# A change to a kernel

A Trainium2 kernel in raw Bass. Each change is traced through the code before it is run; then its result is given, and at the end why.

## The inputs

From the reference program:

~~~python
D_MODEL = 1024
BATCH = 1
SEQ = 128
DEPTH = 2
DEC_BATCH = 1
DEC_SEQ = 256
PAST_LEN = 128
GRID_W = 64
N_EVEN = (DEPTH + 1) // 2
N_ODD = DEPTH // 2
D_A = D_MODEL // 2
D_B = D_MODEL - D_A
A_HEADS = 4
A_DK = D_A // A_HEADS
A_DV = D_A // A_HEADS
B_HEADS = 8
B_DH = D_B // B_HEADS
NA_ROWS = 8
NA_COLS = 16
CHUNK = 32
Q_BLOCK = 128
CONV_W = 3
D_FF = ((8 * D_MODEL // 3 + 127) // 128) * 128
N_MOD = 9
AB_IN = 5 * D_A + 3 * D_B
EPS = 1e-6
LB_MAX = 1.0 - 1e-4
kernel_name = "hybrid_hgrn2_natten_shortconv_diffusion_step"
_drawn_inputs = setup_inputs
def setup_inputs(seed: int = 0) -> dict:
    key = jax.random.key(seed)
    ks = jax.random.split(key, 24)
    D = D_MODEL
    def nrm(k, shape, s):
        return jax.random.normal(k, shape, jnp.float32) * s
    return {
        'x_prompt': nrm(ks[0], (BATCH, SEQ, D), 1.0),
        'x_sample': nrm(ks[1], (DEC_BATCH, DEC_SEQ, D), 1.0),
        'c': nrm(ks[2], (DEC_BATCH, D), 1.0),
        'state_hgrn': nrm(ks[3], (DEC_BATCH, N_EVEN, 2, A_HEADS, A_DK, A_DV), 0.5),
        'cache_k': nrm(ks[4], (DEC_BATCH, N_EVEN, B_HEADS, PAST_LEN, B_DH), 1.0),
        'cache_v': nrm(ks[5], (DEC_BATCH, N_EVEN, B_HEADS, PAST_LEN, B_DH), 1.0),
        'c_ctx': nrm(ks[6], (D,), 1.0),
        'mod_w': nrm(ks[7], (DEPTH, D, N_MOD * D), D ** -0.5),
        'mod_b': nrm(ks[8], (DEPTH, N_MOD * D), 0.02),
        'norm_pre': 1.0 + nrm(ks[9], (DEPTH, 3, D), 0.02),
        'norm_post': 1.0 + nrm(ks[10], (DEPTH, 3, D), 0.02),
        'ffn_w_in': nrm(ks[11], (DEPTH, 2, D, 2 * D_FF), D ** -0.5),
        'ffn_w_out': nrm(ks[12], (DEPTH, 2, D_FF, D), D_FF ** -0.5),
        'ab_w_in': nrm(ks[13], (N_EVEN, D, AB_IN), D ** -0.5),
        'ab_w_out': nrm(ks[14], (N_EVEN, D_A + D_B, D), (D_A + D_B) ** -0.5),
        'a_lb': nrm(ks[15], (N_EVEN, 2, D_A), 1.0),
        'a_gnorm': 1.0 + nrm(ks[16], (N_EVEN, A_DV), 0.02),
        'b_rpb': nrm(ks[17], (N_EVEN, B_HEADS, 2 * NA_ROWS - 1, 2 * NA_COLS - 1), 0.1),
        'cv_w_in': nrm(ks[18], (N_ODD, D, 3 * D), D ** -0.5),
        'cv_conv': nrm(ks[19], (N_ODD, CONV_W, D), CONV_W ** -0.5),
        'cv_w_out': nrm(ks[20], (N_ODD, D, D), D ** -0.5),
    }
def setup_inputs(seed=0):
    import zlib
    import numpy as np
    out = dict(_drawn_inputs(seed))
    spreads = {}
    factors = {'norm_post': 2.95, 'a_gnorm': 4.979, 'b_rpb': 5.025}
    for name, (base, spread) in spreads.items():
        noise = np.random.default_rng([zlib.crc32(name.encode()), seed]).standard_normal(out[name].shape)
        drawn = base * np.exp(spread * noise) if base else spread * noise
        out[name] = __import__('jax').numpy.asarray(drawn.astype(out[name].dtype))
    for name, factor in factors.items():
        out[name] = (out[name] * factor).astype(out[name].dtype)
    return out
~~~

## The kernel

This version passes the check below. Parts that the changes do not touch are left out, as marked.

~~~python
from contextlib import ExitStack
import numpy as np
import concourse.bass as bass
from concourse import mybir
P = 128
D_MODEL, SEQ, DEC_SEQ, DEPTH = 1024, 128, 256, 2
NT = SEQ + DEC_SEQ
GROUPS = ((0, SEQ), (SEQ, NT))
KD = D_MODEL // P
D_FF = 2816
KF = D_FF // P
D_A = D_MODEL // 2
HEADS_A, HEADS_B, DH = 4, 8, 64
# ... lines 14 to 16 left out
TOKS = NT // P
# ... lines 18 to 34 left out
PAR_MOD, PAR_PRE, PAR_POST, PAR_CONV, PAR_LB, PAR_GN, PAR_COND = 0, 144, 192, 240, 264, 272, 273
PAR_ROWS = 289
SUBLAYERS = (("ffn", 0), ("even", 0), ("ffn", 1), ("ffn", 2), ("odd", 0), ("ffn", 3))
# ... lines 38 to 63 left out
def constants():
# ... lines 65 to 74 left out
    order = np.concatenate([np.arange(64)[::-1], 64 + np.arange(64)[::-1]])
    return np.eye(P, dtype=np.float32), masks, window[order]
def ring_order():
    def run(st, a, b):
        return [(st, n) for n in range(a, b)]
    order = run("mod0", 0, 2) + run("in0", 0, 2) + run("mod0", 2, 8)
# ... lines 81 to 87 left out
        elif s in SUMMED:
# ... lines 89 to 109 left out
def plan():
    stages, freed, place, split, mod, summed = {}, [], {}, 0, 0, 0
    for st, n in ring_order():
        if st not in stages:
            stages[st] = dict(m=split, q=mod)
        place[st, n] = len(freed)
        if st in SUMMED.values():
# ... lines 117 to 124 left out
    for st in stages:
        stages[st]["n"] = sum(1 for at in place if at[0] == st)
    return stages, freed, place
def trunk(nc, x_prompt, x_sample, c, state_hgrn, cache_k, cache_v, c_ctx, mod_w, mod_b, norm_pre, norm_post,
# ... lines 129 to 131 left out
    stages, freed, place = plan()
    ctx = ExitStack()
    with ctx:
        def sb(name, shape, dt=F32):
            return ctx.enter_context(nc.sbuf_tensor(name, shape, dt))
        def sem(name):
            return ctx.enter_context(nc.semaphore(name))
        X = sb("X", [P, KD, NT])
# ... lines 140 to 142 left out
        TT = sb("TT", [P, 4, NT])
        SQ = sb("SQ", [P, 2, NT])
# ... lines 145 to 147 left out
        SUMS = sb("SUMS", [P, 3 * NT])
        ACC, ROOT, RSTD = (SUMS[:, i * NT:(i + 1) * NT] for i in range(3))
        IDENT = sb("IDENT", [P, P])
        ONES = sb("ONES", [P, P])
        LMASK = sb("LMASK", [P, LEVELS * P], I32)[:, 0:INNER * BLK].rearrange("p (l t) -> p l t", l=INNER)
        WINDOW = sb("WINDOW", [P, GRID_W])
        PAR = sb("PAR", [P, NT])
# ... lines 155 to 158 left out
        CA = sb("CA", [P, 6, KD, 2])
        CC = sb("CC", [P, 6, KD, 2])
        LBT = sb("LBT", [P, 4, 8])
        SMALL = sb("SMALL", [P, 3, 4])
        STAT = sb("STAT", [P, 8, TOKS])
        EPSC = sb("EPSC", [P, 16])[:, 0:1]
# ... lines 165 to 167 left out
        HH = sb("HH", [P, KD, NT], F32R)
# ... lines 169 to 194 left out
        BQ, BK, BV = mix(0, 4, NT), mix(W15, 4, NT), mix(2 * W15, TOKS, 512)
# ... lines 196 to 202 left out
        QF, KFW, FF, FB, KBW, V, G = (mix(AT0 + i * W15, 4, NT) for i in range(7))
# ... lines 204 to 215 left out
        U = mix(2 * KD * PADDED, 2, PADDED)
        Y = mix((2 * KD + 2) * PADDED, PADDED)
        OUTC = mix((2 * KD + 3) * PADDED + 1, KD, NT)
        XS = mix(0, TOKS, D_MODEL)
        XSQ = mix(TOKS * D_MODEL, TOKS, D_MODEL)
# ... lines 221 to 227 stand in the diff
        half_ready = sem("half_ready")
        half_used = sem("half_used")
# ... lines 230 to 234 left out
        coef_ready = sem("coef_ready")
# ... lines 236 to 242 stand in the diff
        const_set, fold_set = sem("const_set"), sem("fold_set")
        x_set = sem("x_set")
        x_summed = sem("x_summed")
# ... lines 246 to 252 left out
        h_scaled = sem("h_scaled")
        h_full = sem("h_full")
        h_hi = sem("h_hi")
        h_ready = sem("h_ready")
# ... lines 257 to 276 left out
        cat_hi, cat_ready = sem("cat_hi"), sem("cat_ready")
# ... lines 278 to 281 left out
        lvl_mm, lvl_out, lvl_q, lvl_k, lvl_t = (sem(n) for n in ("lvl_mm", "lvl_out", "lvl_q", "lvl_k", "lvl_t"))
# ... lines 283 to 289 stand in the diff
        def ring_at(st, j):
# ... lines 291 to 312 left out
        def split_act(e, st, jj, nk, i=0):
            yield_b = []
            p, uses = ring_at(st, jj)
            for b in range(2):
                def half(b=b, H=2 * stages[st]["m"] + half_of(st, jj, b)):
                    if b == 0:
                        e.wait_ge(raw_landed[p], (i + uses + 1) * 16)
                    e.wait_ge(half_used, i * 12 + (H + 1))
                    e.activation(WH[:, H % 4, 0:nk, :], RAW[:, p, 0:nk, b * P:(b + 1) * P],
                                 ACT.Copy).then_inc(half_hi, 1)
                yield_b.append(half)
            return yield_b
        def split_dve(e, st, jj, nk, i=0):
            out = []
            p, _ = ring_at(st, jj)
            for b in range(2):
                def half(b=b, H=2 * stages[st]["m"] + half_of(st, jj, b)):
                    k = H % 4
                    e.wait_ge(half_hi, i * 12 + (H + 1))
                    e.tensor_tensor(WL[:, k, 0:nk, :], RAW[:, p, 0:nk, b * P:(b + 1) * P],
                                    WH[:, k, 0:nk, :].bitcast(F32), ALU.subtract).then_inc(half_ready, 1)
                out.append(half)
            return out
# ... lines 336 to 350 left out
        def pe_half(e, st, jj, xh, xl, nk, out, first, last, i=0, steps=None):
            H = 2 * stages[st]["m"] + jj
# ... lines 353 to 360 left out
        def pe_four(e, st, outs, order, high_ready, ready, tail):
            H = 2 * stages[st]["m"]
            kh = [(H + b) % 4 for b in range(4)]
            for kk in order[:len(order) - tail]:
                first = kk == order[0]
                high_ready(kk)
                for b in range(4):
                    if first:
                        e.wait_ge(half_hi, H + b + 1)
                    e.matmul(outs[b], WH[:, kh[b], kk, :], HH[:, kk, :], start=first, stop=False)
                for b in range(4):
                    if first:
                        e.wait_ge(half_ready, H + b + 1)
                    e.matmul(outs[b], WL[:, kh[b], kk, :], HH[:, kk, :], start=False, stop=False)
                ready(kk)
                for b in range(4):
                    e.matmul(outs[b], WH[:, kh[b], kk, :], HL[:, kk, :], start=False, stop=False)
                yield
            for kk in order[len(order) - tail:]:
                high_ready(kk)
                ready(kk)
            for b in range(4):
                for kk in order[len(order) - tail:]:
                    last = kk == order[-1]
                    e.matmul(outs[b], WH[:, kh[b], kk, :], HH[:, kk, :], start=False, stop=False)
                    e.matmul(outs[b], WH[:, kh[b], kk, :], HL[:, kk, :], start=False, stop=False)
                    mm = e.matmul(outs[b], WL[:, kh[b], kk, :], HH[:, kk, :], start=False, stop=last)
                mm.then_inc(half_used, 1)
            yield
        def cols3(t):
            return t[:, 0:NT]
# ... lines 392 to 397 stand in the diff
            t = SUMS if q < SUMMED_IN else PARTS
# ... lines 399 to 439 left out
        def _(sp):
            def load(st, jj, src, nk, i=0):
                p, _ = ring_at(st, jj)
                return sp.dma_start(RAW[:, p, 0:nk, :], src).then_inc(raw_landed[p], 16)
            def wait_ring(g):
                if g >= RING:
                    kind, count = freed[g - RING]
                    if kind == "split":
                        sp.wait_ge(half_ready, count)
                    elif kind == "sum":
# ... lines 450 to 455 stand in the diff
            for n in range(2 * TOKS):
                b, t = divmod(n, TOKS)
                half = slice(b * 512, (b + 1) * 512)
                sp.wait_ge(y_ready, n + 1)
                sp.dma_start([y_prompt[0][:, half], y_sample[0, 0:P, half], y_sample[0, P:2 * P, half]][t],
                             rows_of(n)).then_inc(y_stored, 16)
            sp.wait_ge(y_stored, 32 * TOKS)
        @block.gpsimd
        def _(pool):
            pool.memset(ONES[:], 1.0)
# ... lines 466 to 480 stand in the diff
            pool.wait_ge(masks_landed, 16 * 2)
            pool.wait_ge(h_ready, 16)
# ... lines 483 to 494 left out
            for h in range(HEADS_B):
# ... lines 496 to 500 left out
                pool.tensor_tensor(BIAS[h % 2], rows, WINDOW[:].rearrange("p (a b) -> p a b", a=1)
                                   .broadcast_to([P, 6, GRID_W]), ALU.add).then_inc(bias_ready, 1)
# ... lines 503 to 508 left out
            pool.wait_ge(lvl_out, INNER)
# ... lines 510 to 520 stand in the diff
                    (PAR_CONV, cv_conv.rearrange("o w (t p) -> (o w t) p", p=P)),
                    (PAR_LB, a_lb.rearrange("o w (t p) -> (o w t) p", p=P)),
                    (PAR_GN, a_gnorm),
# ... lines 524 to 526 left out
            for r0, src in rows:
                done, n = 0, src.shape[0]
                while done < n:
                    tile, at = divmod(r0 + done, P)
                    k = min(n - done, P - at)
                    act.dma_start(PS[at:at + k, tile, :], src[done:done + k, :]).then_inc(setup_landed, 16)
# ... lines 533 to 541 stand in the diff
                           ACT.Silu).then_inc(cond_ready, 1)
            act.wait_ge(lb_step, 1)
            act.activation(LBT[:, 0, :], LBT[:, 1, :], ACT.Exp).then_inc(lb_step, 1)
            def mod_rows_out(g):
# ... lines 546 to 548 left out
                act.activation(ROWS[:], B[:, 0:256], ACT.Copy).then_inc(mod_rows, 1)
            def mod_cols_out(g):
                B = bank[MOD_BANK[g]]
                act.wait_ge(mod_turned, turned_before(g) + 1)
                act.activation(MOD[:, 8 * g:8 * g + 8, :].rearrange("p t g -> p (t g)"), B[:, 0:16],
                               ACT.Copy).then_inc(mod_cols, 1)
            def folded_out(s, k):
                g = first_group(SUMMED[s]) + k
                act.wait_ge(mod_folded, folds_before(s) + k + 1)
                act.activation(MOD[:, 8 * g:8 * g + 8, :].rearrange("p t g -> p (t g)"), fold_bank(k)[:, 0:16],
                               ACT.Copy).then_inc(mod_cols, 1)
# ... lines 560 to 563 left out
            def open_rows_out(n):
# ... lines 565 to 567 left out
                act.activation(ROWS[:, n % 2 * P:n % 2 * P + P], bank[OPEN_BANK[n]][:, 0:P], ACT.Copy).then_inc(open_rows, 1)
            def open_cols_out(n):
                act.wait_ge(open_turned, n + 1)
                act.activation(MOD[:, 0:16, :].rearrange("p (c t) g -> p c t g", c=2)[:, :, 2 * n:2 * n + 2, :],
# ... lines 572 to 580 stand in the diff
                        if d:
                            open_rows_out(d // 2)
                            open_cols_out(d // 2)
                        act.wait_ge(open_ready, d // 2 + 1)
                    act.wait_ge(h_scaled, 8 * s + d + 1)
                    for g, (t0, t1) in enumerate(GROUPS):
# ... lines 587 to 599 stand in the diff
                B = bank[4 + d % 4]
                o2, y2 = (ACC[:], RSTD[:]) if d == 0 else (SQ[:, d % 2, :], TT[:, 2 + d % 2, :])
# ... lines 602 to 605 left out
                act.activation(o2, cols3(B), ACT.Square).then_inc(out_sq, 1)
# ... lines 607 to 648 left out
            def ffn(s):
# ... lines 650 to 684 left out
            def even(s):
# ... lines 686 to 749 left out
                for step in range(24 + 3):
# ... lines 751 to 762 left out
                    if u < 24:
                        act.wait_ge(s_max, 2 * u + 2)
                        n = NT if head_block(u)[1] else P
                        act.activation(TT[:, u % 3, 0:n], score_bank(u)[:, 0:n], ACT.Exp,
                                       bias=SMALL[:, 0, u % 4:u % 4 + 1], scale=DH ** -0.5,
                                       accum_out=SMALL[:, 1, u % 4:u % 4 + 1]).then_inc(s_exp, 1)
# ... lines 769 to 787 left out
                for lv in range(LEVELS):
# ... lines 789 to 793 left out
                    if lv == 6:
                        act.wait_ge(v_stored, 16)
                        B = level_bank(5)[:, 0:UNITS * BLK].rearrange("p (u t) -> p u t", u=UNITS)
                        for j in range(4):
                            rows, cols = slice(BLK * j, BLK * j + BLK), slice(BLK * (j ^ 1), BLK * (j ^ 1) + BLK)
                            act.activation(ATT[rows, :, cols], B[rows], ACT.Copy).then_inc(att_far, 1)
                    proj(24 + lv)
                act.wait_ge(lvl_mm, 3 * LEVELS)
                for c in range(2):
                    B = bank[c][:, 0:384].rearrange("p (u t) -> p u t", t=64)
                    for j in range(2):
                        rows, cols = slice(64 * j, 64 * j + 64), slice(64 * (j ^ 1), 64 * (j ^ 1) + 64)
                        act.activation(ATT[rows, 6 * c:6 * c + 6, cols], B[rows], ACT.Copy).then_inc(att_far, 1)
                proj(31)
                for h in range(HEADS_A):
                    act.wait_ge(k_turned, h + 1)
                    if h >= 2:
# ... lines 811 to 844 stand in the diff
                        ahead(act, split_act, s, "out", n)[b]()
                        out_tile(s, OUTM, f"out{s}", n, b, 2 * n + b)
                turnover(s, OUTM, 3)
            def odd(s):
# ... lines 849 to 863 left out
                for d in range(KD):
# ... lines 865 to 867 left out
                    for g, (t0, t1) in enumerate(GROUPS):
                        a = act.activation(HH[:, d, t0:t1], CG[:, d, t0 + 1 + g:t1 + 1 + g], ACT.Copy)
                    a.then_inc(cat_hi, 1)
                for n in range(3):
                    for b in range(2):
# ... lines 873 to 888 stand in the diff
            for s in range(6):
                {"ffn": ffn, "even": even, "odd": odd}[SUBLAYERS[s][0]](s)
        @block.vector
# ... lines 892 to 900 stand in the diff
            dve.tensor_tensor(LBT[:, 1, :], lb_in, lb_in, ALU.subtract).then_inc(lb_step, 1)
            dve.wait_ge(lb_step, 2)
            dve.reciprocal(LBT[:, 1, :], LBT[:, 0, :]).then_inc(lb_step, 1)
            dve.wait_ge(lb_step, 3)
            dve.tensor_tensor(LBT[:, 2, :], LBT[:, 0, :], LBT[:, 1, :], ALU.mult).then_inc(lb_step, 1)
            dve.wait_ge(lb_step, 4)
            dve.tensor_tensor(LBT[:, 3, :], LBT[:, 2, :], LBT[:, 2, :], ALU.subtract).then_inc(lb_step, 1)
            dve.wait_ge(lb_step, 5)
# ... lines 909 to 918 stand in the diff
                dve.tensor_tensor(m, m, PAR[:, 8 * g:8 * g + 8].rearrange("p (t g) -> p t g", g=1)
                                  .broadcast_to([P, 8, 2]), ALU.add).then_inc(coef_step, 1)
# ... lines 921 to 932 left out
            def mod_sums(s, q, steps):
# ... lines 934 to 949 left out
                if steps[-1] == KD - 1:
# ... lines 951 to 953 left out
                    dve.tensor_reduce(RED[:, q, :], a.rearrange("p g (b i) -> p (g b) i", i=32), AX.X, ALU.add,
                                      apply_transpose=True).then_inc(mod_reduced, 1)
            def one_over(at, n):
# ... lines 957 to 978 stand in the diff
                dve.wait_ge(h_full, 8 * s + d + 1)
                dve.wait_ge(h_hi, 8 * s + d + 1)
                dve.tensor_tensor(HL[:, d, :], TT[:, 2 + d % 2, :], HH[:, d, :].bitcast(F32),
                                  ALU.subtract).then_inc(h_ready, 1)
            def add_terms(s, d, OUT):
                if d == 0 and s == 5:
                    return
                if d == 0:
# ... lines 987 to 989 left out
                    dve.tensor_tensor(ROOT[:], X[:, 0, :], OUT[:, 0, :], ALU.mult).then_inc(xy_done, 1)
# ... lines 991 to 1016 left out
            def turnover(s, OUT, n):
# ... lines 1018 to 1043 left out
                dve.tensor_tensor(q, q, r, ALU.mult).then_inc(sum_step, 1)
                dve.wait_ge(sum_step, 5 * s + 3)
                dve.tensor_tensor(q, q, STAT[:, 4, :], ALU.add).then_inc(sum_step, 1)
                dve.wait_ge(sum_step, 5 * s + 4)
                dve.tensor_scalar(STAT[:, 4, :], q, 0.0, None, ALU.max).then_inc(sum_step, 1)
# ... lines 1049 to 1052 left out
                if s - 1 in SUMMED:
                    dve.wait_ge(mod_reduced, summed_before(s))
# ... lines 1055 to 1066 stand in the diff
                f, st = SUBLAYERS[s][1], f"in{s}"
                def pair(i, j):
                    nxt = [split_dve(dve, st, j + 2 + q, 8, i) for q in range(2)] if j < 20 else \
                        [split_dve(dve, f"out{s}", q, 8) for q in range(2)]
# ... lines 1071 to 1110 left out
            def even(s):
# ... lines 1112 to 1205 left out
                def cat_lo(ht):
                    dve.wait_ge(cat_hi, ht + 1)
                    dve.tensor_tensor(HL[:, 4 + ht, :], BQ[:, ht, :], HH[:, 4 + ht, :].bitcast(F32),
                                      ALU.subtract).then_inc(cat_ready, 1)
# ... lines 1210 to 1215 left out
                for lv in range(LEVELS):
                    b = 1 << lv
                    for j in range(3):
# ... lines 1219 to 1224 left out
                        dve.tensor_tensor(k, k, two_totals(FF, FB, 512 * j, 256 // b, b, b, 0, b),
                                          ALU.mult).then_inc(lvl_k, 1)
                    for j in range(3):
                        dve.wait_ge(lvl_mm, 3 * lv + j + 1)
                        q = two_halves(QB, QF, 512 * j, 256 // b, b)
                        dve.tensor_tensor(q, q, two_totals(FB, FF, 512 * j, 256 // b, b, b, 0, b),
                                          ALU.mult).then_inc(lvl_q, 1)
                    if lv < INNER:
                        dve.wait_ge(lvl_out, lv) if lv else dve.wait_ge(diag_out, 1)
                        dve.copy_predicated(ATTD, LMASK[:, lv:lv + 1, :].broadcast_to([P, UNITS, BLK]),
                                            level_bank(lv)[:, 0:UNITS * BLK].rearrange("p (u t) -> p u t", u=UNITS)) \
                            .then_inc(lvl_out, 1)
                    for j in range(3):
# ... lines 1238 to 1243 stand in the diff
                    dve.wait_ge(st_mm, h + 1)
                    B = bank[(4, 7)[h % 2]]
                    for w in range(2):
                        k, f = (KFW, KBW)[w], (FF, FB)[w]
                        unit = 1 + w
                        dve.tensor_copy(k[:, h, 0:P], B[:, 256 * w:256 * w + P]).then_inc(st_ready, 1)
# ... lines 1250 to 1274 stand in the diff
                    for b in range(2):
                        ahead(dve, split_dve, s, "out", n_)[b]()
                        add_terms(s, 2 * n_ + b, OUTM)
                turnover(s, OUTM, 3)
            def odd(s):
# ... lines 1280 to 1284 left out
                def conv_lo(d):
                    dve.wait_ge(cat_hi, 8 + d + 1)
# ... lines 1287 to 1339 left out
            def open_coefficients(n):
# ... lines 1341 to 1348 left out
                dve.scalar_tensor_tensor(CA[:, 0, 2 * n:2 * n + 2, :], m[:, 1], 1.0, gain, ALU.add,
                                         ALU.mult).then_inc(open_ready, 1)
            dve.sem_inc(coef_step, 2)
            dve.sem_inc(coef_ready, 2)
            dve.wait_ge(x_set, KD)
            for d in range(KD):
                if d % 2 == 0:
# ... lines 1356 to 1376 stand in the diff
                (p0, uses0), (p1, uses1) = ring_at(st, n), ring_at(st, n + 1)
                if q == 0 and steps[0] == 0:
# ... lines 1379 to 1385 left out
                for kk in steps:
                    for strip in range(4):
                        half = slice((strip % 2) * P, (strip % 2) * P + P)
# ... lines 1389 to 1392 left out
            def mod_four(st, steps):
                g = first_group(st)
                slots = [ring_at(st, n) for n in range(4)]
                if steps[0] == 0:
                    for earlier in range(g - 1, -1, -1):
                        if MOD_BANK.get(earlier) == MOD_BANK[g]:
                            pe.wait_ge(mod_cols, earlier + 1)
                            break
                    for p, uses in slots:
                        pe.wait_ge(raw_landed[p], 16 * (uses + 1))
                for kk in steps:
                    for strip in range(4):
                        mm = pe.matmul(bank[MOD_BANK[g]][32 * strip:32 * strip + 32, 0:256], COND[:, kk, :],
                                       RAW[:, slots[strip][0], kk, :], start=(kk == 0), stop=(kk == KD - 1))
                if steps[-1] == KD - 1:
                    mm.then_inc(mod_used, 4)
            def open_piece(n):
# ... lines 1410 to 1414 left out
                for kk in range(KD):
                    for strip in range(4):
                        half = slice((strip % 2) * P, (strip % 2) * P + P)
# ... lines 1418 to 1463 left out
            def first_four(s):
                steps = pe_four(pe, f"in{s}", [cols3(bank[b]) for b in range(4)], range(KD),
# ... lines 1466 to 1514 left out
            def turnover(s):
# ... lines 1516 to 1524 left out
                sums(bank[0], SQ[:, 1, :], lambda t: W7[:, group(t), :, :].rearrange("p k n -> p (k n)"),
                     lambda t: slice(2 * t * SUM_COLS, 2 * (t + 1) * SUM_COLS), closes=True).then_inc(stat_done, 1)
                mod_four(st, range(1, 2))
# ... lines 1528 to 1539 stand in the diff
                    base = 22 * f + j
# ... lines 1541 to 1557 left out
                def half(i, h):
                    j, b = slot_of(st, h)
                    r, t = j % 3, (2 * (j // 3) + b) % 4
                    if r == 0:
                        pe.wait_ge(out_done, i * 4 + (8 * s + 2 * (j // 3) + b + 1))
                    if b == 0:
                        pe.wait_ge(act_ready, 2 + 22 * f + min(8 * r + 8, KF))
                    if j == 3 and b == 1 and s in SUMMED:
                        pe.wait_ge(mod_cols, first_group(SUMMED[s]) + 2)
                    if h == 23 and s in SUMMED:
                        early_sums(s)
                    pe_half(pe, st, h, lambda kk: AH[:, 8 * r + kk, :], lambda kk: AL[:, 8 * r + kk, :], out_nk(st, j),
                            cols3(bank[4 + t]), r == 0, r == 2, i)
                    if b == 0 and s in SUMMED and j in FOLD_OUT and 4 * FOLD_OUT[j] < summed_slots(s):
                        fold(s, FOLD_OUT[j])
                if s in SUMMED:
                    for h in range(24):
                        half(0, h)
                    pe.wait_ge(mod_cols, between(s + 1))
                else:
                    with pe.Fori(0, 2) as i:
# ... lines 1579 to 1587 stand in the diff
                        d = 2 * n + b
                        pe.wait_ge(out_done, 8 * s + d + 1)
                        pe_half(pe, f"out{s}", d, hh, hl, 8, cols3(bank[4 + d % 4]), True, True)
            def even(s):
                def proj(tau, steps=None):
# ... lines 1593 to 1610 left out
                    H = 2 * (stages[f"in{s}"]["m"] + j)
# ... lines 1612 to 1647 left out
                def scores(u):
                    ht, i = u // 6, head_block(u)[1]
# ... lines 1650 to 1760 left out
                def states(h):
                    pe.wait_ge(k_copied, h + 1)
                    if h >= 2:
                        pe.wait_ge(st_ready, 4 * (h - 1))
                    for j, blk in enumerate((0, 1, 0, 2)):
                        mm = pe.matmul(bank[(4, 7)[h % 2]][:, j * P:(j + 1) * P], KTOK[:, h % 2, j, :],
                                       VT[:, blk, h * P:(h + 1) * P], start=True, stop=True)
# ... lines 1768 to 1774 stand in the diff
                pe.wait_ge(att_far, 8)
                pe.wait_ge(att_near, 4)
                for h in range(HEADS_A):
# ... lines 1778 to 1781 left out
                for h in range(HEADS_A):
                    pe.wait_ge(st_ready, 4 * h + 4)
# ... lines 1784 to 1790 left out
                    if h >= 1:
# ... lines 1792 to 1800 stand in the diff
                turnover(s)
            def odd(s):
                first_four(s)
                for tau in range(4, 24):
                    if tau >= 20:
                        pe.wait_ge(conv_step, 4 * (tau - 20) + 1)
                    elif tau >= 4:
                        pe.wait_ge(proj_out, 32 + tau - 3)
# ... lines 1809 to 1815 stand in the diff
            pe.sem_inc(silu_done, 2)
# ... lines 1817 to 1829 stand in the diff
            pe.sem_inc(mod_turned, 2)
            for s in range(6):
                {"ffn": ffn, "even": even, "odd": odd}[SUBLAYERS[s][0]](s)
_INS = ['x_prompt', 'x_sample', 'c', 'state_hgrn', 'cache_k', 'cache_v', 'c_ctx', 'mod_w', 'mod_b', 'norm_pre',
# ... lines 1834 to 1851 left out
~~~

## The check

Each version is built for the chip and then run in the instruction-level simulator with its race detector on. The run must end, and the outputs must be finite and agree with the reference within bounds. A version can fail by a data race, a semaphore race, a deadlock, NaN or inf, wrong values, a read of memory that it has not written, or a refusal by the build. The simulator fills memory that was never written with NaN and refuses most reads of bytes that still belong to an earlier tile.

## Change 1, to the kernel above

~~~diff
--- before.py
+++ after.py
@@ -221,7 +221,7 @@
         PS = TT[:, 0:1, :].rearrange("p a (t n) -> p (a t) n", t=3)
         bank = [ctx.enter_context(nc.psum_tensor(f"bank{i}", [P, 512], F32)) for i in range(8)]
         raw_landed = [sem(f"raw_landed{i}") for i in range(RING)]
-        setup_landed = sem("setup_landed")
+        ident_landed, setup_landed = sem("ident_landed"), sem("setup_landed")
         x_landed = sem("x_landed")
         masks_landed = sem("masks_landed")
         half_hi = sem("half_hi")
@@ -236,7 +236,7 @@
         open_rows, open_turned, open_cols, open_biased, open_ready = (
             sem(n) for n in ("open_rows", "open_turned", "open_cols", "open_biased", "open_ready"))
         coef_step = sem("coef_step")
-        tp_done = sem("tp_done")
+        tp_done, x_turned = sem("tp_done"), sem("x_turned")
         par_ready = sem("par_ready")
         cond_ready = sem("cond_ready")
         lb_step = sem("lb_step")
@@ -283,7 +283,7 @@
         state_landed, state_stored = sem("state_landed"), sem("state_stored")
         k_turned, k_copied, st_mm, st_ready = sem("k_turned"), sem("k_copied"), sem("st_mm"), sem("st_ready")
         o_mm, o_sq, o_copied, o_stat, o_root = (sem(n) for n in ("o_mm", "o_sq", "o_copied", "o_stat", "o_root"))
-        o_step = sem("o_step")
+        o_gated, o_rstd, o_bcast, o_step = sem("o_gated"), sem("o_rstd"), sem("o_bcast"), sem("o_step")
         pads_set, conv_step, conv_done = sem("pads_set"), sem("conv_step"), sem("conv_done")
         x_rows, out_rows, x_copied = sem("x_rows"), sem("out_rows"), sem("x_copied")
         y_ready, y_stored = sem("y_ready"), sem("y_stored")
@@ -392,6 +392,10 @@
         def rows_of(n):
             b, t = divmod(n, TOKS)
             return XS[:, t, b * 512:(b + 1) * 512]
+        def head_sums(h):
+            return bank[h][:, NT:NT + 16 * TOKS].rearrange("p (t n) -> p t n", t=TOKS)
+        def h_home(s, d):
+            return TT[:, d % 2 if s == 0 else d // 7, :] if s == 0 or d % 2 == 0 or d == 7 else cols3(bank[7])
         def sum_out(B, k):
             return B[:, 0:6 * SUM_COLS].rearrange("p (t k n) -> p t k n", t=TOKS, k=2)[:, :, k, 0]
         def partial(s, q):
@@ -450,6 +454,9 @@
                         sp.wait_ge(mod_step, 16 * count)
                     else:
                         sp.wait_ge(mod_used, count)
+            xr = [x_prompt[0], x_sample[0, 0:P], x_sample[0, P:2 * P]]
+            for t in range(TOKS):
+                sp.dma_start(XS[:, t, :], xr[t]).then_inc(x_landed, 16)
             for st, n in ring_order():
                 wait_ring(place[st, n])
                 load(st, n, *src_of(st, n))
@@ -466,15 +473,10 @@
             pool.memset(COND[:], 0.0)
             pool.memset(W7[:], 1.0)
             pool.memset(EPSC[:], EPS).then_inc(const_set, 1)
-            def first_splits(st):
-                pool.wait_ge(half_ready, 2 * stages[st]["m"])
-                for n in range(2):
-                    for half in split_dve(pool, st, n, 8):
-                        half()
             def half_low(st):
                 pool.wait_ge(half_ready, 2 * stages[st]["m"] + 3)
                 split_dve(pool, st, 1, 8)[1]()
-            first_splits("in0")
+            pool.wait_ge(h_ready, 8)
             pool.dma_start(LMASK, level_masks).then_inc(masks_landed, 16)
             pool.dma_start(WINDOW[:], window_mask).then_inc(masks_landed, 16)
             half_low("in1")
@@ -510,11 +512,15 @@
             for j in range(4):
                 at = slice(BLK * j, BLK * j + BLK)
                 pool.tensor_copy(ATT[at, :, at], ATTD[at]).then_inc(att_near, 1)
+            pool.wait_ge(st_ready, 4 * HEADS_A)
+            for w in range(2):
+                pool.dma_start(state_new[0, 0, w].rearrange("h k v -> k h v"),
+                               (KFW, KBW)[w][:, :, 0:P]).then_inc(state_stored, 16)
             for s in range(2, 6):
                 half_low(f"in{s}")
         @block.scalar
         def _(act):
-            act.dma_start(IDENT[:], identity).then_inc(setup_landed, 16)
+            act.dma_start(IDENT[:], identity).then_inc(ident_landed, 16)
             rows = [(PAR_MOD, mod_b.rearrange("l (t p) -> (l t) p", p=P)),
                     (PAR_PRE, norm_pre.rearrange("l j (t p) -> (l j t) p", p=P)),
                     (PAR_POST, norm_post.rearrange("l j (t p) -> (l j t) p", p=P)),
@@ -533,9 +539,10 @@
                     done += k
                     n_par += 1
             assert n_par == 10, n_par
-            xr = [x_prompt[0], x_sample[0, 0:P], x_sample[0, P:2 * P]]
             for t in range(TOKS):
-                act.dma_start(XS[:, t, :], xr[t]).then_inc(x_landed, 16)
+                act.wait_ge(x_landed, 16 * TOKS)
+                act.activation(XSQ[:, t, :], XS[:, t, :], ACT.Square,
+                               accum_out=STAT[:, 4, t:t + 1]).then_inc(x_summed, 1)
             act.wait_ge(par_ready, 1)
             act.wait_ge(const_set, 1)
             act.activation(COND[:, :, 0:2], PAR[:, PAR_COND:PAR_COND + 16].rearrange("p (g k) -> p k g", g=2),
@@ -572,9 +579,11 @@
                                bank[OPEN_BANK[n]][:, 0:8].rearrange("p (c t g) -> p c t g", c=2, t=2),
                                ACT.Copy).then_inc(open_cols, 1)
             def h_source(s, d):
-                return cols3(bank[7]) if s else TT[:, d % 2, :]
+                return h_home(s, d)
             def high_parts(s):
                 if s:
+                    if SUBLAYERS[s][0] == "ffn":
+                        act.activation(STAT[:, 7, 0:1], EPSC[:], ACT.Silu)
                     act.wait_ge(coef_ready, 3 * s + 2)
                 for d in range(KD):
                     if s == 0 and d % 2 == 0:
@@ -587,13 +596,13 @@
                         a = act.activation(HH[:, d, t0:t1], h_source(s, d)[:, t0:t1], ACT.Identity,
                                            bias=MOD[:, 24 * s + d, g:g + 1], scale=CA[:, s, d, g:g + 1])
                     a.then_inc(h_hi, 1)
-                    if s:
+                    if s and d in range(1, 7):
                         act.wait_ge(h_ready, 8 * s + d - 1)
                         for g, (t0, t1) in enumerate(GROUPS):
                             a = act.activation(TT[:, 2 + d % 2, t0:t1], h_source(s, d)[:, t0:t1], ACT.Identity,
                                                bias=MOD[:, 24 * s + d, g:g + 1], scale=CA[:, s, d, g:g + 1])
                         a.then_inc(h_full, 1)
-                    if SUBLAYERS[s][0] == "ffn" and d == (3 if s else 7):
+                    if s == 0 and d == 7:
                         act.activation(STAT[:, 7, 0:1], EPSC[:], ACT.Silu)
             def tile_squares(s, st, n, b, d):
                 act.wait_ge(half_used, used(st, n, b))
@@ -811,34 +820,25 @@
                         act.wait_ge(st_mm, h - 1)
                     act.activation(KTOK[:, h % 2].rearrange("p j t -> p (j t)"), bank[5 + h % 2][:],
                                    ACT.Copy).then_inc(k_copied, 1)
-                for ht in range(4):
-                    act.activation(HH[:, 4 + ht, :], BQ[:, ht, :], ACT.Copy).then_inc(cat_hi, 1)
+                    for ht in range(2 * h - 2, 2 * h) if h in (1, 2) else ():
+                        act.activation(HH[:, 4 + ht, :], BQ[:, ht, :], ACT.Copy).then_inc(cat_hi, 1)
+                act.activation(STAT[:, 7, 1:2], EPSC[:], ACT.Sqrt)
                 def head_root(h):
                     act.wait_ge(o_stat, h + 1)
-                    if h >= 1:
-                        act.wait_ge(o_step, 3 * (h - 1) + 1)
-                    act.activation(ROOT[:], cols3(bank[h]), ACT.Sqrt, bias=EPSC[:, 0:1],
+                    act.activation(STAT[:, h, :], head_sums(h)[:, :, 0], ACT.Sqrt, bias=EPSC[:, 0:1],
                                    scale=1.0 / P).then_inc(o_root, 1)
                 for h in range(HEADS_A):
-                    act.wait_ge(st_ready, 4 * h + 4)
-                    if h == 0:
-                        act.wait_ge(st_ready, 4 * HEADS_A)
-                        for w in range(2):
-                            act.dma_start(state_new[0, 0, w].rearrange("h k v -> k h v"),
-                                          (KFW, KBW)[w][:, :, 0:P]).then_inc(state_stored, 16)
                     act.wait_ge(o_mm, h + 1)
                     if h >= 2:
                         act.wait_ge(o_stat, h - 1)
                     act.activation(SQ[:, h % 2, :], cols3(bank[h]), ACT.Square).then_inc(o_sq, 1)
                     act.activation(FF[:, h, :], cols3(bank[h]), ACT.Copy).then_inc(o_copied, 1)
-                    if h == 1:
-                        head_root(0)
-                for h in range(1, HEADS_A + 1):
-                    if h < HEADS_A:
-                        head_root(h)
                     if h >= 1:
-                        act.wait_ge(o_step, 3 * h)
-                        act.activation(HH[:, h - 1, :], FF[:, h - 1, :], ACT.Copy).then_inc(cat_hi, 1)
+                        head_root(h - 1)
+                head_root(HEADS_A - 1)
+                for h in range(HEADS_A):
+                    act.wait_ge(o_step, h + 1)
+                    act.activation(HH[:, h, :], FF[:, h, :], ACT.Copy).then_inc(cat_hi, 1)
                 act.wait_ge(state_stored, 32)
                 for n in range(3):
                     for b in range(2):
@@ -873,16 +873,9 @@
                         ahead(act, split_act, s, "out", n)[b]()
                         out_tile(s, OUTC, f"out{s}", n, b, 2 * n + b)
                 turnover(s, OUTC, 3)
-            for t in range(TOKS):
-                act.wait_ge(x_landed, 16 * TOKS)
-                act.activation(XSQ[:, t, :], XS[:, t, :], ACT.Square,
-                               accum_out=STAT[:, 4, t:t + 1]).then_inc(x_summed, 1)
             root(STAT[:, 4, :], 5, (x_summed, TOKS))
             open_rows_out(0)
             open_cols_out(0)
-            for n in range(2):
-                for half in split_act(act, "in0", n, 8):
-                    half()
             act.sem_inc(mod_rows, 2)
             act.sem_inc(mod_cols, 2)
             high_parts(0)
@@ -892,9 +885,15 @@
         def _(dve):
             dve.sem_inc(gated, 2)
             dve.sem_inc(act_ready, 2)
+            def x_tiles(d0, d1):
+                for d in range(d0, d1):
+                    dve.wait_ge(x_turned, d + 1)
+                    dve.tensor_copy(X[:, d, :], cols3(bank[1 + d % 4])).then_inc(x_set, 1)
+            x_tiles(0, 4)
             dve.wait_ge(tp_done, 1)
             dve.tensor_copy(PAR[:, 0:PAR_ROWS], bank[0][:, 0:PAR_ROWS]).then_inc(par_ready, 1)
-            dve.wait_ge(setup_landed, 16 * 11)
+            x_tiles(4, KD)
+            dve.wait_ge(ident_landed, 16)
             dve.tensor_reduce(FOLD[:], IDENT[:].rearrange("p (q r) -> p r q", r=32), AX.X, ALU.add).then_inc(fold_set, 1)
             lb_in = PAR[:, PAR_LB:PAR_LB + 8]
             dve.wait_ge(par_ready, 1)
@@ -909,10 +908,6 @@
             dve.tensor_scalar(LBT[:, 2, :], LBT[:, 3, :], 0.0, LB_MAX, ALU.max, ALU.min).then_inc(lb_step, 1)
             dve.wait_ge(lb_step, 6)
             dve.tensor_scalar(LBT[:, 3, :], LBT[:, 2, :], -1.0, 1.0, ALU.mult, ALU.add).then_inc(lb_step, 1)
-            dve.wait_ge(cond_ready, 1)
-            for d in range(KD):
-                dve.wait_ge(tp_done, 2 + d)
-                dve.tensor_copy(X[:, d, :], cols3(bank[1 + d % 4])).then_inc(x_set, 1)
             def coefficients(g):
                 m = MOD[:, 8 * g:8 * g + 8, :]
                 dve.wait_ge(mod_cols, g + 1)
@@ -957,22 +952,18 @@
                 dve.wait_ge(root_done, n)
                 dve.reciprocal(STAT[:, at + 1, :], STAT[:, at, :]).then_inc(rstd_done, 1)
             def scaled(s, d):
-                if s and d == 0:
+                if s and d == 1:
                     dve.wait_ge(out_done, 4 + 8 * s)
-                elif s:
-                    dve.wait_ge(h_hi, 8 * s + d)
-                    dve.wait_ge(h_full, 8 * s + d)
-                elif d >= 2:
-                    dve.wait_ge(h_hi, d - 1)
-                    dve.wait_ge(h_full, d - 1)
-                dve.tensor_tensor(cols3(bank[7]) if s else TT[:, d % 2, :], X[:, d, :], cols3(bank[5]),
-                                  ALU.mult).then_inc(h_scaled, 1)
+                if d >= 2:
+                    dve.wait_ge(h_hi, 8 * s + d - 1)
+                    dve.wait_ge(h_full, 8 * s + d - 1)
+                dve.tensor_tensor(h_home(s, d), X[:, d, :], cols3(bank[5]), ALU.mult).then_inc(h_scaled, 1)
             def full(s, d):
                 dve.wait_ge(h_scaled, 8 * s + d + 1)
                 if d >= 2:
                     dve.wait_ge(h_ready, 8 * s + d - 1)
                 for g, (t0, t1) in enumerate(GROUPS):
-                    x = dve.tensor_scalar(TT[:, 2 + d % 2, t0:t1], TT[:, d % 2, t0:t1], CA[:, s, d, g:g + 1],
+                    x = dve.tensor_scalar(TT[:, 2 + d % 2, t0:t1], h_home(s, d)[:, t0:t1], CA[:, s, d, g:g + 1],
                                           MOD[:, 24 * s + d, g:g + 1], ALU.mult, ALU.add)
                 x.then_inc(h_full, 1)
             def low(s, d):
@@ -1055,12 +1046,14 @@
                 dve.wait_ge(row_bcast, 2 * s + 1)
                 dve.wait_ge(x_new, 8 * (s - 1) + 1)
                 scaled(s, 0)
+                full(s, 0)
                 for d in range(1, KD):
                     scale_y(s - 1, OUT, d)
                     add_y(OUT, d, 8 * (s - 1) + d + 1)
                     dve.wait_ge(x_new, 8 * (s - 1) + d + 1)
                     scaled(s, d)
                     low(s, d - 1)
+                full(s, KD - 1)
                 low(s, KD - 1)
                 dve.wait_ge(half_ready, 2 * stages[f"in{s}"]["m"] + 4)
             def ffn(s):
@@ -1238,6 +1231,8 @@
                         totals(lv, j)
                     if 1 <= lv <= 4:
                         split_dve(dve, f"in{s}", 14 + (lv - 1) // 2, 8)[(lv - 1) % 2]()
+                for j in range(4):
+                    split_dve(dve, f"out{s}", j // 2, 8)[j % 2]()
                 dve.wait_ge(state_landed, 16)
                 dve.wait_ge(lvl_t, 3 * LEVELS)
                 for h in range(HEADS_A):
@@ -1250,25 +1245,32 @@
                         dve.scalar_tensor_tensor(k[:, h, P:2 * P], ST[:, 4 * w + h, :], f[:, h, unit * P:unit * P + 1],
                                                  B[:, 256 * w + P:256 * w + 256], ALU.mult, ALU.add) \
                             .then_inc(st_ready, 1)
-                for ht in range(4):
-                    cat_lo(ht)
-                for j in range(4):
-                    split_dve(dve, f"out{s}", j // 2, 8)[j % 2]()
+                    cat_lo(h)
                 def head_lo(h):
                     dve.wait_ge(cat_hi, 4 + h + 1)
                     dve.tensor_tensor(HL[:, h, :], FF[:, h, :], HH[:, h, :].bitcast(F32),
                                       ALU.subtract).then_inc(cat_ready, 1)
                 dve.wait_ge(proj_out, 32)
+                def head_gate(h):
+                    dve.wait_ge(o_copied, h + 1)
+                    dve.scalar_tensor_tensor(FF[:, h, :], FF[:, h, :], PAR[:, PAR_GN:PAR_GN + 1], G[:, h, :],
+                                             ALU.mult, ALU.mult).then_inc(o_gated, 1)
+                def head_rstd(h):
+                    dve.wait_ge(o_root, h + 1)
+                    dve.reciprocal(STAT[:, h, :], STAT[:, h, :]).then_inc(o_rstd, 1)
+                def head_scale(h):
+                    dve.wait_ge(o_gated, h + 1)
+                    dve.wait_ge(o_bcast, h + 1)
+                    dve.tensor_tensor(FF[:, h, :], FF[:, h, :], cols3(bank[h]), ALU.mult).then_inc(o_step, 1)
+                head_gate(0)
+                for h in range(1, HEADS_A):
+                    head_gate(h)
+                    head_rstd(h - 1)
+                head_rstd(HEADS_A - 1)
                 for h in range(HEADS_A):
-                    dve.wait_ge(o_root, h + 1)
-                    dve.reciprocal(RSTD[:], ROOT[:]).then_inc(o_step, 1)
+                    head_scale(h)
                     if h:
                         head_lo(h - 1)
-                    dve.wait_ge(o_step, 3 * h + 1)
-                    dve.tensor_tensor(FF[:, h, :], FF[:, h, :], RSTD[:], ALU.mult).then_inc(o_step, 1)
-                    dve.wait_ge(o_step, 3 * h + 2)
-                    dve.scalar_tensor_tensor(FF[:, h, :], FF[:, h, :], PAR[:, PAR_GN:PAR_GN + 1], G[:, h, :],
-                                             ALU.mult, ALU.mult).then_inc(o_step, 1)
                 head_lo(HEADS_A - 1)
                 dve.wait_ge(half_ready, 2 * stages[f"out{s}"]["m"] + 4)
                 for n_ in range(3):
@@ -1356,21 +1358,34 @@
                     open_coefficients(d // 2)
                     dve.wait_ge(open_ready, d // 2 + 1)
                 full(0, d)
+                if d < 2:
+                    for half in split_dve(dve, "in0", d, 8):
+                        half()
                 if 1 <= d < KD - 1:
                     scaled(0, d + 1)
                 low(0, d)
-            dve.wait_ge(half_ready, 4)
             for s in range(6):
                 {"ffn": ffn, "even": even, "odd": odd}[SUBLAYERS[s][0]](s)
         @block.tensor
         def _(pe):
             pe.sem_inc(half_used, 4)
             pe.wait_ge(const_set, 1)
-            pe.wait_ge(setup_landed, 16 * 11)
+            pe.wait_ge(ident_landed, 16)
+            pe.wait_ge(x_landed, 16 * TOKS)
+            def x_turn(d0, d1):
+                for d in range(d0, d1):
+                    if d >= 4:
+                        pe.wait_ge(x_set, d - 3)
+                    for t in range(TOKS):
+                        mm = pe.transpose(bank[1 + d % 4][:, t * P:(t + 1) * P], XS[:, t, d * P:(d + 1) * P], IDENT[:])
+                    mm.then_inc(x_turned, 1)
+            x_turn(0, 4)
+            pe.wait_ge(setup_landed, 16 * 10)
             for t in range(3):
                 n = min(P, PAR_ROWS - t * P)
                 mm = pe.transpose(bank[0][:, t * P:t * P + n], PS[0:n, t, :], IDENT[0:n, 0:n])
             mm.then_inc(tp_done, 1)
+            x_turn(4, KD)
             def mod_pair(st, n, steps=range(KD)):
                 k = 4 * first_group(st) + n
                 g, q = divmod(k, 4)
@@ -1528,12 +1543,13 @@
                 pe.wait_ge(xy_done, 8 * s + 8)
                 sums(bank[1], TT[:, 1, :], lambda t: CC[:, s, 7, group(t):group(t) + 1].broadcast_to([P, SUM_COLS]),
                      lambda t: sum_at(t, 0), closes=True).then_inc(stat_done, 1)
-                mod_four(st, range(2, 5))
+                mod_four(st, range(2, 3))
                 pe.wait_ge(rstd_done, 2 * s + 2)
                 spread(bank[4], 1)
+                mod_four(st, range(3, 4))
                 pe.wait_ge(rstd_done, 2 * s + 3)
                 spread(bank[5], 6)
-                mod_four(st, range(5, KD))
+                mod_four(st, range(4, KD))
             def ffn(s):
                 f, st = SUBLAYERS[s][1], f"in{s}"
                 def pair(i, j):
@@ -1579,9 +1595,9 @@
                         for h in range(12):
                             half(i, h)
                 turnover(s)
-            def out_four(s, order, ready):
+            def out_four(s, order, ready, tail):
                 pe.wait_ge(out_done, 8 * s + 4)
-                return pe_four(pe, f"out{s}", [cols3(bank[4 + b]) for b in range(4)], order, ready, ready, 1)
+                return pe_four(pe, f"out{s}", [cols3(bank[4 + b]) for b in range(4)], order, ready, ready, tail)
             def out_small(s):
                 for n in range(2, 4):
                     for b in range(2):
@@ -1768,7 +1784,16 @@
                     mm.then_inc(st_mm, 1)
                 def head_stat(h):
                     pe.wait_ge(o_copied, h + 1)
-                    pe.matmul(cols3(bank[h]), ONES[:], SQ[:, h % 2, :], start=True, stop=True).then_inc(o_stat, 1)
+                    for t in range(TOKS):
+                        mm = pe.matmul(head_sums(h)[:, t, :], SQ[:, h % 2, t * P:(t + 1) * P], ONES[:, 0:16],
+                                       start=True, stop=True)
+                    mm.then_inc(o_stat, 1)
+                def head_spread(h):
+                    pe.wait_ge(o_rstd, h + 1)
+                    for t in range(TOKS):
+                        mm = pe.matmul(bank[h][:, t * P:(t + 1) * P], STAT[:, h, t:t + 1].broadcast_to([P, P]), IDENT[:],
+                                       start=True, stop=True)
+                    mm.then_inc(o_bcast, 1)
                 pe.wait_ge(mod_cols, first_group("modD"))
                 turn_keys(0)
                 turn_keys(1)
@@ -1792,9 +1817,14 @@
                         head_stat(h - 1)
                 def cat_wait(kk):
                     pe.wait_ge(cat_ready, kk - 4 + 1 if kk >= 4 else 4 + kk + 1)
-                steps = out_four(s, (4, 5, 6, 7, 0, 1, 2, 3), cat_wait)
+                steps = out_four(s, (4, 5, 6, 7, 0, 1, 2, 3), cat_wait, 4)
                 next(steps)
                 head_stat(HEADS_A - 1)
+                head_spread(0)
+                head_spread(1)
+                next(steps)
+                head_spread(2)
+                head_spread(3)
                 for _ in steps:
                     pass
                 out_small(s)
@@ -1809,7 +1839,7 @@
                     pe_half(pe, f"in{s}", tau, hh, hl, 8, cols3(bank[tau % 4]), True, True)
                     if tau == 4:
                         mod_turn(between(s))
-                for _ in out_four(s, range(KD), lambda kk: pe.wait_ge(cat_ready, 8 + kk + 1)):
+                for _ in out_four(s, range(KD), lambda kk: pe.wait_ge(cat_ready, 8 + kk + 1), 1):
                     pass
                 out_small(s)
                 turnover(s)
@@ -1817,13 +1847,6 @@
             pe.sem_inc(out_done, 4)
             pe.wait_ge(cond_ready, 1)
             open_piece(0)
-            pe.wait_ge(x_landed, 16 * TOKS)
-            for d in range(KD):
-                if d >= 4:
-                    pe.wait_ge(x_set, d - 3)
-                for t in range(TOKS):
-                    mm = pe.transpose(bank[1 + d % 4][:, t * P:(t + 1) * P], XS[:, t, d * P:(d + 1) * P], IDENT[:])
-                mm.then_inc(tp_done, 1)
             pe.wait_ge(rstd_done, 1)
             spread(bank[5], 6)
             open_turn(0)
~~~

### Trace

1. Diff, hunk by hunk.
 - Semaphores `ident_landed`, `x_turned`, `o_gated`, `o_rstd`, `o_bcast` are added.
 - Helpers `head_sums` (bank h, columns 384 to 431) and `h_home` are added.
 - SP: the three `XS` loads come to its head, before the ring loads.
 - Pool: `first_splits("in0")` is dropped, `wait_ge(h_ready, 8)` added, and the `state_new` stores moved here.
 - Act: IDENT has its own semaphore; the `XSQ` squares come early; the `Silu` warm-ups move; full parts are made for d 1 to 6 only; the head block is rewritten; `split_act(act, "in0", n, 8)` is removed.
 - DVE: `x_tiles` comes early; `scaled`/`full` use `h_home`; the out splits move ahead of the states; the head block is rewritten; `split_dve(dve, "in0", d, 8)` is added for d < 2, and `wait_ge(half_ready, 4)` is dropped.
 - PE: `x_turn` comes early; `mod_four` ranges are re-cut; `head_stat` is narrow; `head_spread` is added; `out_four` takes a tail.

2. Start-up loads. SP issues three `XS` DMAs, so `x_landed` reaches 48. Act waits `16 * TOKS` = 48 before each Square, and PE waits 48 before `x_turn`. 48 is the full sum of all three, so no partial count can pass. IDENT alone gives `ident_landed` 16, and PE and DVE wait 16. The parameter loads give ten increments (`assert n_par == 10`), and PE waits `16 * 10` before reading `PS`. The counts agree.

3. `x_turn`. d = 0..3 fill banks 1..4; DVE `x_tiles(0, 4)` waits `x_turned` 1..4 and gives `x_set` 1..4. PE then transposes parameters into bank 0 (`tp_done` 1), DVE copies PAR, and PE d = 4 waits `x_set` 1, d = 7 waits 4. DVE `x_tiles(4, KD)` waits 5..8. Could PE and DVE block each other? PE's d = 4 needs only DVE's first copy, which precedes the `tp_done` wait in DVE order, so this runs through. `tp_done` is now waited only at 1.

4. Who makes the high and low halves of `in0` slots 0 and 1? `split_act.half` waits `raw_landed` and `half_used`, writes `WH[:, H % 4]`, and does `.then_inc(half_hi, 1)`. `split_dve.half` does `e.wait_ge(half_hi, i * 12 + (H + 1))`, then reads `WH` and gives `half_ready`. Before the change Act ran `split_act(act, "in0", n, 8)` for n = 0, 1, and Pool ran the low parts in `first_splits("in0")`. After it, DVE runs the low parts. The Act block with the high parts is a minus line: `-                for half in split_act(act, "in0", n, 8):`.

5. Is it put back elsewhere? Act's plus lines are: the Square loop; `return h_home(s, d)`; the Silu at `if s:`; `if s and d in range(1, 7)`; `if s == 0 and d == 7`; the `cat_hi` copies, the Sqrt warm-up, the roots, squares and final copies. None is a `split_act`. `high_parts` is fully printed between its two hunks: for s = 0 it opens rows and columns, waits `open_ready` and `h_scaled`, and writes `HH`. It touches neither `WH` nor `half_hi`. The hunk at 873 goes from 16 lines to 9: four lines for the squares and three for the split, so nothing replaces them.

6. Could a line left out already give these four increments? The left-out lines are unchanged. Counts in `split_act` are exact: H for `in0` starts at `2 * m`, with m the split count at the first `in0` slot, and `half_hi` is waited as H + 1. Had an unseen line also split slots 0 and 1, the earlier version would have split them twice and shifted every later count. The printed `sem_inc` presets raise `half_used`, `gated`, `act_ready`, `mod_rows`, `mod_cols`, `coef_step` and others, never `half_hi`. Act's own ffn code, which is left out, runs only after `high_parts(0)`.

7. Running the opening by hand. DVE at d = 0: `scaled` for the first tile, then `full(0, 0)`, then `split_dve(dve, "in0", 0, 8)`, whose first half waits `half_hi` >= 1. The value is 0. DVE stops there, before `low(0, 0)` and before d = 1.
 Act in `high_parts(0)`: tiles whose `h_scaled` was given (d = 0, and d = 1 at most, as `scaled(0, d + 1)` runs only for d >= 1) are written to `HH`. At d = 2 it calls `open_rows_out(1)` and then needs `open_ready` 2 and `h_scaled` 3, both from DVE instructions after the stuck wait. The first comes from `open_coefficients`, the second from `scaled(0, 2)` at the end of DVE's d = 1 pass.
 So Act never reaches `ffn(0)`, where a later split could raise `half_hi`. Pool sits at `h_ready` 8, and `h_ready` comes from DVE `low`. PE in `first_four(0)` waits `half_hi` and `half_ready` in `pe_four`. No engine left can raise `half_hi`, and the cycle closes on every schedule.

8. Could another fault stop it earlier? Bank 0 is read by DVE into PAR before `par_ready`, and banks 1..4 are emptied before DVE reaches `one_over`, whose `rstd_done` PE waits for before `spread`. Which bank `open_piece(0)` uses is left out; in the earlier order it came before the transposes into banks 1..4 and its rows were read after them. The first Squares write `XSQ`, a region apart from `XS` (offset `TOKS * D_MODEL`). No printed line shows a race here.

9. `h_home` for s > 0. d = 0, 2, 4, 6 use `TT[:, 0]`, d = 1, 3, 5 use bank 7, d = 7 uses `TT[:, 1]`. `scaled(s, d)` for d >= 2 waits `h_hi` and `h_full` 8s + d - 1, so tile d - 2 has been read. DVE gives `h_full` for d = 0 before `scaled(s, 1)`, and for d = 7 after `low(s, 6)` has waited 8s + 7, so the two incrementing engines are ordered.

10. Head block. `head_sums` ends at column 432 of 512. PE `head_stat` follows `o_copied`, so Act's reads of bank h are over. `head_spread` follows `o_rstd`, itself after Act's root read of the same bank. Three `start=True` matmuls share a bank on disjoint columns, each complete alone; the Trainium skill says `first_mm` clears bits and not data, so earlier columns keep their values. DVE `cat_lo(0)` inside the state loop waits on Act's h = 1 trip, which needs `k_turned` 2, and PE turns keys 0 and 1 first. This part is sound.

11. Pool's `state_new` stores wait `st_ready` 16, all of DVE's state writes, and Act waits `state_stored` 32. Sound too.

12. Weighing. The head rewrite and `h_home` hold in the printed lines. The removal of the only `split_act` for `in0` slots 0 and 1 leaves DVE's first added split waiting for a `half_hi` that nothing can raise, certain on every schedule and early in the run. The forecast is a deadlock in the opening of sublayer 0.

Verdict before the run: it deadlocks (chance of passing: 4 in 100).

### Result

The version deadlocked.

~~~text
DeadlockException: Deadlock detected!
simulate(): machine quiescent with 43 timeline(s) still parked — deadlock:
  core 0 I-3099: parked on SemWait { wait: SyncWait { sync_type: semaphore, id: 110, ant_name: Some("half_hi"), wait_mode: sem_ge_imm, wait_value: Some(1), wait_reg: None }, receive_overhead_ns: 7 }
  core 0 I-557: parked on SemWait { wait: SyncWait { sync_type: semaphore, id: 146, ant_name: Some("h_ready"), wait_mode: sem_ge_imm, wait_value: Some(8), wait_reg: None }, receive_overhead_ns: 8 }
  core 0 I-66: parked on SemWait { wait: SyncWait { sync_type: semaphore, id: 111, ant_name: Some("half_ready"), wait_mode: sem_ge_imm, wait_value: Some(2), wait_reg: None }, receive_overhead_ns: 0 }
  core 0 I-677: parked on SemWait { wait: SyncWait { sync_type: semaphore, id: 122, ant_name: Some("open_turned"), wait_mode: sem_ge_imm, wait_value: Some(2), wait_reg: None }, receive_overhead_ns: 8 }
  core 0 I-7632: parked on SemWait { wait: SyncWait { sync_type: semaphore, id: 110, ant_name: Some("half_hi"), wait_mode: sem_ge_imm, wait_value: Some(1), wait_reg: None }, receive_overhead_ns: 29 }
[cut]
~~~

## Trying a fix

Step 7 found this: the `half_hi` waits for 1 (I-3099, I-7632) lack the removed `split_act(act, "in0", n, 8)`; Pool's `h_ready` 8 and Act's `open_turned` 2 are consequences. The repair restores four high halves before `high_parts(0)`, keeping DVE's low halves. The message is cut.

~~~diff
--- before.py
+++ after.py
@@ -877,4 +877,7 @@
             open_rows_out(0)
             open_cols_out(0)
+            for n in range(2):
+                for half in split_act(act, "in0", n, 8):
+                    half()
             act.sem_inc(mod_rows, 2)
             act.sem_inc(mod_cols, 2)
~~~

Act raises `half_hi` to 4 before it needs anything from the stuck DVE loop; the preset `half_used` 4 covers its waits. DVE then gives `half_ready` 1 to 4 once each, since Pool's first splits stay removed. No count shifts. The remaining risk is a later race hidden by the early stop, in the head block, `h_home` or STAT reuse; their printed waits look ordered, so passing is likely. Chance of passing: 84 in 100.

The patched version passed the check.

The pass confirms that the four missing `half_hi` increments were the fault and that no further failure was hidden behind them in the simulator; the patched version was not run on a chip. The patch cures the fault: it restores the counts and the bytes of `WH`. DVE keeps the low halves, and only the deletion of Act's block is undone. The try rests partly on lines left out, the body of `root` and the waits of `open_rows_out`; in the failed run Act had passed them and stood at `open_turned` 2 while DVE stood at its first split.

## Why change 1 failed

The rule is the code's: a `wait_ge` needs an increment that some engine can still issue. Before the change, Act's splits stood ahead of `high_parts(0)`, so the high halves were counted before Act needed any tile from DVE's opening loop. A chip would hang too; the Trainium skill's page on debugging hangs names unsatisfiable semaphore waits as a cause (not run).

The trace in hindsight. Steps 4 to 7 decided it.

Step 7 skips a stall: "calls `open_rows_out(1)` and then needs `open_ready` 2". `open_cols_out(1)` stands between, and Act is parked there on `open_turned` 2, which is likely PE's to give. The missing `half_hi` at its root is unchanged.

Step 6 reasoned about left-out lines; the message's unmet `half_hi` 1 settles that doubt. Step 5's list of Act's plus lines leaves out the `IDENT` load and names the head squares, which are unchanged lines; neither is a split. Step 8 left the bank of `open_piece(0)` open, and the printed lines do not show its "rows were read after them"; step 10 relied on partly unprinted PE order. The deadlocked run does not reach the head block; the patched version holds those lines unchanged and passes.

To carry over. When a change moves or deletes a block, list the semaphore increments that the block gave and find, for each wait that remains, lines that still give its count without needing any work that stands behind that wait.
